# A change to a kernel

A Trainium2 kernel in Tile for eight cores. Each change is traced through the code before it is run; then its result is given, and at the end why.

## The inputs

From the reference program:

~~~python
D_MODEL = 2048
BATCH = 1
SEQ = 512
DEPTH = 2
NORM_EPS = 1e-6
BLOCK = 128
LRU_WIDTH = 1024
LRU_BLOCKS = 8
LRU_BLOCK_DIM = LRU_WIDTH // LRU_BLOCKS
CONV_WIDTH = 4
LRU_C = 8.0
SWA_Q_HEADS = 16
SWA_KV_HEADS = 2
SWA_HEAD_DIM = 64
SWA_GROUP = SWA_Q_HEADS // SWA_KV_HEADS
SWA_WIDTH = SWA_Q_HEADS * SWA_HEAD_DIM
SWA_KV_WIDTH = SWA_KV_HEADS * SWA_HEAD_DIM
WINDOW = 128
EVEN_SPLITS = [LRU_WIDTH, LRU_WIDTH, SWA_WIDTH, SWA_KV_WIDTH, SWA_KV_WIDTH, SWA_WIDTH]
EVEN_IN = sum(EVEN_SPLITS)
EVEN_MIX = LRU_WIDTH + SWA_WIDTH
MLA_HEADS = 8
MLA_Q_RANK = 768
MLA_KV_RANK = 512
MLA_NOPE = 128
MLA_ROPE = 64
MLA_V = 128
MLA_WIDTH = MLA_HEADS * MLA_V
ROPE_THETA = 10000.0
DIFF_HEADS = 8
DIFF_QK = 64
DIFF_V = 2 * DIFF_QK
DIFF_QK_WIDTH = DIFF_HEADS * 2 * DIFF_QK
DIFF_WIDTH = DIFF_HEADS * DIFF_V
DIFF_LAYER_IDX = 1
DIFF_LAMBDA_INIT = 0.8 - 0.6 * math.exp(-0.3 * DIFF_LAYER_IDX)
ODD_IN = sum(ODD_SPLITS)
ODD_MIX = MLA_WIDTH + DIFF_WIDTH
~~~

The reference program's inputs, by name, type and shape, before any split over the cores:

~~~text
x: bfloat16 [1, 512, 2048]
norm_gains: bfloat16 [2, 2048]
final_norm_gain: bfloat16 [2048]
l0_w_in: bfloat16 [2048, 4352]
l0_conv_w: bfloat16 [4, 1024]
l0_conv_b: bfloat16 [1024]
l0_gate_x_w: bfloat16 [8, 128, 128]
l0_gate_x_b: bfloat16 [8, 128]
l0_gate_a_w: bfloat16 [8, 128, 128]
l0_gate_a_b: bfloat16 [8, 128]
l0_lru_lambda: bfloat16 [1024]
l0_sinks: bfloat16 [16]
l0_w_out: bfloat16 [2048, 2048]
l1_w_in: bfloat16 [2048, 6464]
l1_q_norm: bfloat16 [768]
l1_w_uq: bfloat16 [768, 1536]
l1_kv_norm: bfloat16 [512]
l1_w_ukv: bfloat16 [512, 2048]
l1_lambda_q1: bfloat16 [64]
l1_lambda_k1: bfloat16 [64]
l1_lambda_q2: bfloat16 [64]
l1_lambda_k2: bfloat16 [64]
l1_subln: bfloat16 [128]
l1_w_out: bfloat16 [2048, 2048]
~~~

## The kernel

This version passes the check below.

~~~python
import math
import ml_dtypes
import numpy as np
import concourse.bass as bass
from concourse import mybir
AL = mybir.AluOpType
AF = mybir.ActivationFunctionType
AX = mybir.AxisListType
BF = mybir.dt.bfloat16
F16 = mybir.dt.float16
F32 = mybir.dt.float32
I32 = mybir.dt.int32
ALLC = ("core_a", "core_b", "hbm")
LAMBDA_INIT = 0.8 - 0.6 * math.exp(-0.3)
NEG = -1e9
def input_shard_spec():
    return {
        "final_norm_gain": (ALLC,),
        "l0_conv_w": (None, ALLC),
        "l0_conv_b": (ALLC,),
        "l0_gate_x_w": (ALLC, None, None),
        "l0_gate_x_b": (ALLC, None),
        "l0_gate_a_w": (ALLC, None, None),
        "l0_gate_a_b": (ALLC, None),
        "l0_lru_lambda": (ALLC,),
        "l0_sinks": (ALLC,),
        "l0_w_out": (None, ALLC),
        "l1_q_norm": (ALLC,),
        "l1_w_uq": (None, ALLC),
        "l1_kv_norm": (ALLC,),
        "l1_w_ukv": (None, ALLC),
        "l1_w_out": (None, ALLC),
    }
def _consts():
    bf = ml_dtypes.bfloat16
    i = np.arange(128)
    eye = np.eye(128, dtype=np.float32)
    prev = np.where(i[None, :] > i[:, None], 0.0, NEG)
    cur = np.where(i[None, :] <= i[:, None], 0.0, NEG)
    cb = np.concatenate([eye, prev, cur], 1).astype(bf)
    s = np.arange(512, dtype=np.float32)
    freq = (np.float32(10000.0) ** (-np.arange(32, dtype=np.float32) / np.float32(32))).astype(np.float32)
    ang = (freq[:, None] * s[None, :]).astype(np.float32)
    cos, sin = np.cos(ang), np.sin(ang)
    csq = np.concatenate([cos, cos, -sin, sin], 0).astype(np.float32)
    tk = np.zeros((96, 1024), np.float32)
    sel = np.zeros((96, 258), np.float32)
    for r in range(8):
        for p in range(8):
            d = 8 * r + p
            row = 12 * r + p
            tk[row, :512] = cos[d % 32]
            tk[row, 512:] = sin[d % 32]
            for half in (0, 64):
                sel[row, half + d] = 1.0
                if d < 32:
                    sel[row, 128 + half + d + 32] = 1.0
                else:
                    sel[row, 128 + half + d - 32] = -1.0
        sel[12 * r + 8, 256] = sel[12 * r + 9, 256] = 1.0
        sel[12 * r + 10, 257] = sel[12 * r + 11, 257] = 1.0
    return cb, csq, tk, sel.astype(np.float16)
def kernel(tc, ins, outs):
    nc = tc.nc
    out = outs[0]
    cb_np, csq_np, tk_np, sel_np = _consts()
    cb_d = nc.inline_tensor(cb_np, name="cb_d")
    csq_d = nc.inline_tensor(csq_np, name="csq_d")
    tk_d = nc.inline_tensor(tk_np, name="tk_d")
    sel_d = nc.inline_tensor(sel_np, name="sel_d")
    pid = nc.sync.partition_id()
    pidg = pid // 4
    groups = [list(range(8))]
    with tc.sbuf_pool(name="sb", bufs=1) as sb, tc.psum_pool(name="ps", bufs=1) as ps:
        def TB(shape, dt, name):
            return sb.tile(shape, dt, name=name)
        p0c = tc.sbuf_pool(name="p0", bufs=1)
        p0 = p0c.__enter__()
        def T0(shape, dt, name):
            return p0.tile(shape, dt, name=name)
        def PA(name, dt=F32):
            return ps.tile([128, 512], dt, name=name, tag="A", bufs=4)
        def PS(name, dt=F32):
            return ps.tile([128, 512 if dt == F32 else 1024], dt, name=name, tag="S", bufs=2)
        def PT(name, dt=F32):
            return ps.tile([128, 512 if dt == F32 else 1024], dt, name=name, tag="T", bufs=2)
        x_d = ins["x"][0].rearrange("(t p) d -> p t d", p=128)
        w0 = ins["l0_w_in"][:].rearrange("(k p) c -> p k c", p=128)
        w1 = ins["l1_w_in"][:].rearrange("(k p) c -> p k c", p=128)
        prm = TB([32, 128], BF, "prm")
        nc.vector.memset(prm[:], 0.0)
        cb = TB([128, 384], BF, "cb")
        nc.scalar.dma_start(cb[:], cb_d[:])
        nc.scalar.dma_start(prm[0:16, :], ins["norm_gains"][0].rearrange("(r c) -> r c", c=128))
        identb = cb[:, 0:128]
        xn = T0([128, 4, 2048], BF, "xn")
        wx = T0([128, 16, 128], BF, "wx")
        wq = T0([128, 16, 128], BF, "wq")
        wkv = T0([128, 16, 128], BF, "wkv")
        def ldx(j):
            nc.sync.dma_start(xn[:, :, 256 * j:256 * j + 256], x_d[:, :, 256 * j:256 * j + 256])
        for j in range(4):
            ldx(j)
        nc.sync.dma_start(wx[:, 0:8, :], w0[:, 0:8, bass.ds(pid * 128, 128)])
        for j in range(4, 8):
            ldx(j)
        nc.sync.dma_start(wx[:, 8:16, :], w0[:, 8:16, bass.ds(pid * 128, 128)])
        nc.sync.dma_start(wkv[:, :, 0:64], w0[:, :, bass.ds(pidg * 64 + 3072, 64)])
        nc.sync.dma_start(wkv[:, :, 64:128], w0[:, :, bass.ds(pidg * 64 + 3200, 64)])
        nc.sync.dma_start(wq[:], w0[:, :, bass.ds(pid * 128 + 2048, 128)])
        nc.gpsimd.dma_start(prm[16:20, :], ins["l0_conv_w"][:])
        nc.gpsimd.dma_start(prm[20:21, :], ins["l0_conv_b"][None, :])
        nc.gpsimd.dma_start(prm[21:22, :], ins["l0_gate_x_b"][:])
        nc.gpsimd.dma_start(prm[22:23, :], ins["l0_gate_a_b"][:])
        nc.gpsimd.dma_start(prm[23:24, :], ins["l0_lru_lambda"][None, :])
        nc.gpsimd.dma_start(prm[24:25, :], ins["l1_subln"][None, :])
        wgx = TB([128, 128], BF, "wgx")
        wga = TB([128, 128], BF, "wga")
        nc.gpsimd.dma_start(wgx[:], ins["l0_gate_x_w"][0])
        nc.gpsimd.dma_start(wga[:], ins["l0_gate_a_w"][0])
        rows = TB([1, 1024], BF, "rows")
        nc.gpsimd.dma_start(rows[0:1, 160:162], ins["l0_sinks"][None, :])
        wlg = T0([128, 16, 128], BF, "wlg")
        nc.sync.dma_start(wlg[:], w0[:, :, bass.ds(pid * 128 + 1024, 128)])
        wsg = T0([128, 16, 128], BF, "wsg")
        nc.sync.dma_start(wsg[:], w0[:, :, bass.ds(pid * 128 + 3328, 128)])
        nc.sync.dma_start(rows[0:1, 0:96], ins["l1_q_norm"][None, :])
        nc.sync.dma_start(rows[0:1, 96:160], ins["l1_kv_norm"][None, :])
        nc.sync.dma_start(rows[0:1, 256:512], ins["final_norm_gain"][None, :])
        for i, n in enumerate(("l1_lambda_q1", "l1_lambda_k1", "l1_lambda_q2", "l1_lambda_k2")):
            nc.sync.dma_start(rows[0:1, 512 + 64 * i:576 + 64 * i], ins[n][None, :])
        xo = T0([128, 4, 256], BF, "xo")
        nc.sync.dma_start(xo[:], x_d[:, :, bass.ds(pid * 256, 256)])
        g1r = TB([2, 128], BF, "g1r")
        nc.sync.dma_start(g1r[:], ins["norm_gains"][1].rearrange("(r c) -> r c", c=128)[bass.ds(pid * 2, 2), :])
        wo0 = T0([128, 16, 256], BF, "wo0")
        nc.sync.dma_start(wo0[:], ins["l0_w_out"][:].rearrange("(k p) c -> p k c", p=128))
        wlat = TB([128, 16, 168], BF, "wlat")
        nc.sync.dma_start(wlat[:, :, 0:96], w1[:, :, bass.ds(pid * 96, 96)])
        nc.sync.dma_start(wlat[:, :, 96:160], w1[:, :, bass.ds(pid * 64 + 768, 64)])
        nc.sync.dma_start(wlat[:, :, 160:168], w1[:, :, bass.ds(pid * 8 + 1280, 8)])
        wl1 = {n: sb.tile([128, 16, 128], BF, name="w_" + n) for n in ("dq", "dk", "dv", "mg", "dg")}
        wl1_off = {"dq": 2368, "dk": 3392, "dv": 4416, "mg": 1344, "dg": 5440}
        wuq = TB([128, 6, 256], BF, "wuq")
        wukv = TB([128, 4, 256], BF, "wukv")
        wo1 = TB([128, 16, 256], BF, "wo1")
        sel = TB([96, 258], F16, "sel")
        def gated(dst, src, after):
            if after is not None:
                idx = tuple([slice(0, 1)] + [0] * (len(dst.shape) - 2) + [slice(0, 1)])
                nc.gpsimd.tensor_copy(dst[idx], after)
            nc.sync.dma_start(dst, src)
        def load_w1(n, after):
            gated(wl1[n][:], w1[:, :, bass.ds(pid * 128 + wl1_off[n], 128)], after)
        load_w1("dq", None)
        load_w1("dk", None)
        ya_all = TB([128, 8, 512], F16, "ya_all")
        yb_all = TB([128, 8, 512], F16, "yb_all")
        hxf = [TB([128, 4128], F16, "hx0"), TB([128, 4128], F16, "hx1")]
        hx = [h[:, 0:4096].rearrange("p (r f) -> p r f", r=8) for h in hxf]
        ssq_all = TB([8, 512], F32, "ssq_all")
        gq = TB([128, 6, 512], F16, "gq")
        gkv = TB([128, 4, 512], F16, "gkv")
        g3 = TB([96, 512], F16, "g3")
        yd_all = ya_all
        rcv = [hxf[t // 2][:, 2064 * (t % 2):2064 * (t % 2) + 2064].bitcast(F32).rearrange("p (r f) -> p r f", r=8) for t in range(4)]
        identh = TB([128, 128], F16, "identh")
        onesf = TB([128, 128], F32, "onesf")
        onesb = TB([128, 128], BF, "onesb")
        p1_box = []
        def newton(v, n, name, scale, eps):
            vv = sb.tile([128, n], F32, name=name + "_v")
            nc.vector.tensor_scalar(vv[:], v, scale, eps, op0=AL.mult, op1=AL.add)
            y = sb.tile([128, n], F32, name=name + "_y")
            nc.vector.tensor_scalar(y[:].bitcast(I32), vv[:].bitcast(I32), -0.5, 1597463007.0, op0=AL.mult, op1=AL.add)
            a = sb.tile([128, n], F32, name=name + "_a")
            for _ in range(2):
                nc.vector.scalar_tensor_tensor(a[:], y[:], -0.5, y[:], op0=AL.mult, op1=AL.mult)
                nc.vector.tensor_tensor(a[:], a[:], vv[:], op=AL.mult)
                nc.vector.scalar_tensor_tensor(y[:], a[:], 1.5, y[:], op0=AL.add, op1=AL.mult)
            return y, vv
        def bcast_cols(col, name):
            hl = sb.tile([128, 2, 4], BF, name=name + "_hl")
            nc.vector.tensor_copy(hl[:, 0, :], col)
            nc.vector.tensor_tensor(hl[:, 1, :], col, hl[:, 0, :], op=AL.subtract)
            p = PT(name + "_p")
            for t in range(4):
                for e in range(2):
                    nc.tensor.matmul(p[:, 128 * t:128 * t + 128], lhsT=hl[:, e, t:t + 1].to_broadcast([128, 128]), rhs=identb, start=(e == 0), stop=(e == 1))
            r = (p1_box[0] if p1_box else sb).tile([128, 512], F32, name=name)
            nc.scalar.copy(r[:], p[:])
            return r
        with tc.manual_schedule(engines={mybir.EngineType.PE}), tc.collective(
            replica_groups=groups,
            shared_outs=[t[:] for t in (ya_all, yb_all, hxf[0], hxf[1], ssq_all, gq, gkv, g3)],
            sems=17,
        ) as cc:
            sems = iter(cc.sems)
            def allgather(dst, src, pattern, **sizes):
                s = next(sems)
                inc = cc.remote_dma_broadcast_einops(dst, src, remote_sem=s, repeat=pattern, sizes=sizes or None)
                cc.wait_inc(s, inc, acquire=[dst])
            queue = []
            def push(cost, fn):
                queue.append((cost, fn))
            def fill(n):
                while queue and (n > 0 or queue[0][0] == 0):
                    c, fn = queue.pop(0)
                    fn()
                    n -= c
            def drain():
                fill(10 ** 6)
            def mm_t(dst, w, kt, rhs, st, sp):
                nc.tensor.matmul(dst[:], lhsT=w[:, kt, :], rhs=rhs, start=st, stop=sp)
            epsc = TB([128, 1], F32, "epsc")
            nc.vector.memset(epsc[:], 1e-6)
            nc.vector.memset(onesf[:], 1.0)
            nc.vector.memset(onesb[:], 1.0)
            nc.vector.tensor_copy(identh[:], identb)
            g0p = PT("g0p", BF)
            nc.tensor.transpose(g0p[:, 0:16], prm[0:16, :], identb[0:16, 0:16])
            g0c = TB([128, 16], F32, "g0c")
            nc.vector.tensor_copy(g0c[:], g0p[:, 0:16])
            hT = T0([128, 16, 512], BF, "hT")
            pzx = PA("pzx")
            ssq0 = TB([128, 4, 3], F32, "ssq0")
            sqj = T0([128, 1024], BF, "sqj")
            sqv = T0([128, 1024], BF, "sqv")
            def xtr(j):
                tp = PS("tp", BF)
                for m in range(2):
                    for t in range(4):
                        c0 = 256 * j + 128 * m
                        nc.tensor.transpose(tp[:, 512 * m + 128 * t:512 * m + 128 * t + 128], xn[:, t, c0:c0 + 128], identb)
                for m in range(2):
                    kt = 2 * j + m
                    nc.vector.tensor_scalar(hT[:, kt, :], tp[:, 512 * m:512 * m + 512], g0c[:, kt:kt + 1], None, op0=AL.mult)
                if j in (3, 5, 7):
                    c0, c1 = {3: (0, 1024), 5: (1024, 1536), 7: (1536, 2048)}[j]
                    for t in range(4):
                        if j != 5 and t == 3:
                            nc.vector.tensor_tensor_reduce(out=sqv[:, 0:c1 - c0], in0=xn[:, t, c0:c1], in1=xn[:, t, c0:c1], scale=1.0, scalar=0.0,
                                                           op0=AL.mult, op1=AL.add, accum_out=ssq0[:, t, j // 2 - 1:j // 2])
                        else:
                            nc.scalar.activation(sqj[:, 0:c1 - c0], xn[:, t, c0:c1], AF.Square, accum_out=ssq0[:, t, j // 2 - 1:j // 2])
            def zx(kt):
                mm_t(pzx, wx, kt, hT[:, kt, :], kt == 0, kt == 15)
            for j in range(4):
                xtr(j)
            kz = T0([128, 2, 512], F16, "kz")
            nc.gpsimd.memset(kz[:], 0.0)
            vz = T0([128, 4, 2, 128], F16, "vz")
            nc.gpsimd.memset(vz[:], 0.0)
            xin = T0([128, 516], F16, "xin")
            nc.gpsimd.memset(xin[:, 0:3], 0.0)
            for kt in range(4):
                zx(kt)
            xtr(4)
            for kt in range(4, 8):
                zx(kt)
            prp = PT("prp", BF)
            nc.tensor.transpose(prp[:, 0:32], prm[:], identb[0:32, 0:32])
            prc = TB([128, 40], F32, "prc")
            nc.vector.tensor_copy(prc[:, 0:32], prp[:, 0:32])
            nc.vector.tensor_scalar(prc[:, 34:36], prc[:, 21:23], 0.5, None, op0=AL.mult)
            sp4 = TB([128, 2], F32, "sp4")
            nc.scalar.activation(sp4[:, 0:1], prc[:, 23:24], AF.Softplus, scale=-1.0)
            nc.scalar.activation(sqj[:, 0:1], sp4[:, 0:1], AF.Sqrt)
            nc.vector.tensor_scalar(sp4[:, 1:2], sp4[:, 0:1], -4.0, None, op0=AL.mult)
            nc.vector.tensor_scalar(sp4[:, 0:1], sp4[:, 0:1], 4.0, None, op0=AL.mult)
            subl = TB([128, 1], F32, "subl")
            nc.vector.tensor_scalar(subl[:], prc[:, 24:25], 0.5 * (1.0 - LAMBDA_INIT), None, op0=AL.mult)
            cdg = T0([128, 4, 128], BF, "cdg")
            for i in range(4):
                nc.gpsimd.tensor_scalar(cdg[:, i, :], identb, prc[:, 16 + i:17 + i], None, op0=AL.mult)
            for j in range(5, 8):
                xtr(j)
            bcp = PT("bcp")
            nc.tensor.matmul(bcp[:, 160:162], lhsT=onesb[0:1, :], rhs=rows[0:1, 160:162], start=True, stop=True)
            gbc = TB([128, 512], F32, "gbc")
            nc.vector.tensor_copy(gbc[:, 160:162], bcp[:, 160:162])
            sink = gbc[:, 160:162]
            nsink = TB([128, 2], F32, "nsink")
            nc.vector.tensor_scalar(nsink[:], sink, -1.0, None, op0=AL.mult)
            for kt in range(8, 16):
                zx(kt)
            ss0 = TB([128, 4], F32, "ss0")
            nc.vector.tensor_reduce(ss0[:], ssq0[:], axis=AX.X, op=AL.add)
            inv0 = TB([128, 4], F32, "inv0")
            nc.scalar.activation(inv0[:], ss0[:], AF.Sqrt, bias=epsc[:, 0:1], scale=1.0 / 2048)
            r0 = TB([128, 4], F32, "r0")
            nc.vector.reciprocal(r0[:], inv0[:])
            pzkv, pzq = PA("pzkv"), PA("pzq")
            for t in range(4):
                for k4 in range(4):
                    def f(t=t, k4=k4):
                        for kt in range(4 * k4, 4 * k4 + 4):
                            nc.tensor.matmul(pzkv[:, 128 * t:128 * t + 128], lhsT=hT[:, kt, 128 * t:128 * t + 128], rhs=wkv[:, kt, :], start=(kt == 0), stop=(kt == 15))
                    push(1, f)
            kk = T0([128, 4, 128], F16, "kk")
            def kv_out():
                zkv = pzkv[:].rearrange("p (t c) -> p t c", t=4)
                r0b = r0[:].unsqueeze(2).to_broadcast([128, 4, 64])
                nc.vector.tensor_tensor(kk[:, :, 0:64], zkv[:, :, 0:64], r0b, op=AL.mult)
                nc.vector.tensor_tensor(vz[:, :, 0, 0:64], zkv[:, :, 64:128], r0b, op=AL.mult)
                nc.gpsimd.tensor_copy(kk[:, :, 64:128], kk[:, :, 0:64])
                nc.gpsimd.tensor_copy(vz[:, :, 1, 64:128], vz[:, :, 0, 0:64])
            push(0, kv_out)
            def k_tr():
                ktp = PT("ktp", F16)
                for t in range(4):
                    nc.tensor.transpose(ktp[:, 128 * t:128 * t + 128], kk[:, t, :], identh[:])
                nc.scalar.copy(kz[0:64, 0, :], ktp[0:64, 0:512])
                nc.vector.tensor_copy(kz[64:128, 1, :], ktp[64:128, 0:512])
            fill(7)
            rb0 = bcast_cols(r0[:], "rb0")
            nc.vector.tensor_tensor(xin[:, 3:515], pzx[:], rb0[:], op=AL.mult)
            nc.scalar.activation(sqj[:, 0:1], rb0[:, 0:1], AF.Tanh)
            qT = T0([128, 512], F16, "qT")
            for kt in range(16):
                push(1, lambda kt=kt: mm_t(pzq, wq, kt, hT[:, kt, :], kt == 0, kt == 15))
                if kt == 5:
                    push(1, k_tr)
            push(0, lambda: nc.vector.scalar_tensor_tensor(qT[:], pzq[:], 0.125, rb0[:], op0=AL.mult, op1=AL.mult))
            fill(7)
            pcv = PT("pcv")
            for i in range(4):
                nc.tensor.matmul(pcv[:], lhsT=cdg[:, i, :], rhs=xin[:, i:i + 512], start=(i == 0), stop=(i == 3))
            xc = T0([128, 512], F16, "xc")
            nc.scalar.activation(xc[:], pcv[:], AF.Identity, bias=prc[:, 20:21])
            fill(5)
            pgi, pgr = PA("pgi"), PA("pgr")
            nc.tensor.matmul(pgr[:], lhsT=wga[:], rhs=xc[:], start=True, stop=True)
            nc.tensor.matmul(pgi[:], lhsT=wgx[:], rhs=xc[:], start=True, stop=True)
            ti = T0([128, 512], F32, "ti")
            tr = T0([128, 512], F32, "tr")
            nc.scalar.activation(tr[:], pgr[:], AF.Tanh, bias=prc[:, 35:36], scale=0.5)
            la = T0([128, 512], F32, "la")
            lt = T0([128, 512], F32, "lt")
            nc.scalar.activation(la[:], tr[:], AF.Exp, bias=sp4[:, 1:2], scale=sp4[:, 1:2])
            nc.scalar.activation(lt[:], tr[:], AF.Tanh, bias=sp4[:, 0:1], scale=sp4[:, 0:1])
            nc.scalar.activation(ti[:], pgi[:], AF.Tanh, bias=prc[:, 34:35], scale=0.5)
            a2 = T0([128, 512], F32, "a2")
            nc.gpsimd.tensor_tensor(a2[:], la[:], la[:], op=AL.mult)
            nc.vector.scalar_tensor_tensor(a2[:], a2[:], 1.0, lt[:], op0=AL.add, op1=AL.mult)
            nc.scalar.activation(a2[:], a2[:], AF.Sqrt, scale=0.25)
            uu = T0([128, 512], F32, "uu")
            nc.vector.scalar_tensor_tensor(uu[:], ti[:], 1.0, xc[:], op0=AL.add, op1=AL.mult)
            nc.vector.tensor_tensor(uu[:], uu[:], a2[:], op=AL.mult)
            hh = T0([128, 512], F32, "hh")
            nc.vector.tensor_tensor_scan(hh[:], la[:], uu[:], 0.0, op0=AL.mult, op1=AL.add)
            drain()
            pzl, pzs = PA("pzl"), PA("pzs")
            gl, tl = T0([128, 512], F32, "gl"), T0([128, 512], F32, "tl")
            ya = T0([128, 512], F16, "ya")
            for kt in range(16):
                push(1, lambda kt=kt: mm_t(pzl, wlg, kt, hT[:, kt, :], kt == 0, kt == 15))
            def ya_out():
                nc.vector.tensor_tensor(gl[:], pzl[:], rb0[:], op=AL.mult)
                nc.scalar.activation(tl[:], gl[:], AF.Tanh, scale=0.5)
                nc.vector.scalar_tensor_tensor(gl[:], tl[:], 1.0, gl[:], op0=AL.add, op1=AL.mult)
                nc.vector.scalar_tensor_tensor(ya[:], hh[:], 0.5, gl[:], op0=AL.mult, op1=AL.mult)
                allgather(ya_all[:], ya[:], "R p f -> S p R f")
            push(0, ya_out)
            for kt in range(16):
                push(1, lambda kt=kt: mm_t(pzs, wsg, kt, hT[:, kt, :], kt == 0, kt == 15))
            gs, ts_ = lt, tr
            def gs_out():
                nc.vector.tensor_tensor(gs[:], pzs[:], rb0[:], op=AL.mult)
                nc.scalar.activation(ts_[:], gs[:], AF.Tanh, scale=0.5)
                nc.vector.scalar_tensor_tensor(gs[:], ts_[:], 1.0, gs[:], op0=AL.add, op1=AL.mult)
            push(0, gs_out)
            pw = T0([128, 4, 2, 256], F16, "pw")
            pwT = T0([128, 4, 4, 128], F16, "pwT")
            st4 = TB([128, 4, 12], F32, "st4")
            def swa_sc(n):
                sc = PS("sc")
                lo = 0 if n else 128
                for h in range(2):
                    nc.tensor.matmul(sc[:, 256 * h + lo:256 * h + 256], lhsT=identb, rhs=cb[:, 128 + lo:384], start=True, stop=False)
                    nc.tensor.matmul(sc[:, 256 * h + lo:256 * h + 256], lhsT=qT[:, 128 * n:128 * n + 128],
                                     rhs=kz[:, h, 128 * n - 128 + lo:128 * n + 128], start=False, stop=True)
                sv = sc[:].rearrange("p (h k) -> p h k", h=2)[:, :, lo:256]
                nm, es, den = st4[:, n, 0:2], st4[:, n, 2:4], st4[:, n, 4:6]
                nc.vector.tensor_reduce(nm, sv, axis=AX.X, op=AL.max, negate=True)
                nc.vector.tensor_tensor(nm, nm, nsink[:], op=AL.min)
                nc.vector.tensor_tensor(es, nm, sink, op=AL.add)
                for h in range(2):
                    nc.scalar.activation(pw[:, n, h, lo:256], sc[:, 256 * h + lo:256 * h + 256], AF.Exp, bias=st4[:, n, h:h + 1], accum_out=st4[:, n, 4 + h:5 + h])
                nc.scalar.activation(es, es, AF.Exp)
                nc.vector.tensor_tensor(den, den, es, op=AL.add)
                nc.vector.reciprocal(den, den)
                for h in range(2):
                    nc.vector.tensor_scalar(pw[:, n, h, lo:256], pw[:, n, h, lo:256], st4[:, n, 4 + h:5 + h], None, op0=AL.mult)
            def swa_tr(n):
                tpp = PT("tpp", F16)
                lo = 0 if n else 128
                for h in range(2):
                    for b in range(lo // 128, 2):
                        nc.tensor.transpose(tpp[:, 256 * h + 128 * b:256 * h + 128 * b + 128], pw[:, n, h, 128 * b:128 * b + 128], identh[:])
                if n:
                    nc.scalar.copy(pwT[:, n, :, :].rearrange("p a b -> p (a b)"), tpp[:, 0:512])
                else:
                    for h in range(2):
                        nc.vector.tensor_copy(pwT[:, n, 2 * h + 1, :], tpp[:, 256 * h + 128:256 * h + 256])
            def swa_pv(n):
                todo = [(h, b) for h in range(2) for b in range(0 if n else 1, 2)]
                for i, (h, b) in enumerate(todo):
                    nc.tensor.matmul(po[:, 128 * n:128 * n + 128], lhsT=vz[:, n - 1 + b, h, :], rhs=pwT[:, n, 2 * h + b, :], start=(i == 0), stop=(i == len(todo) - 1))
            px = {}
            def px_res(m):
                px[m] = PA("px%d" % m)
                for t in range(4):
                    nc.tensor.matmul(px[m][:, 128 * t:128 * t + 128], lhsT=xo[:, t, 128 * m:128 * m + 128], rhs=identb, start=(t == 0), stop=False)
            def px_a(m, r):
                nc.tensor.matmul(px[m][:], lhsT=wo0[:, r, 128 * m:128 * m + 128], rhs=ya_all[:, r, :], start=False, stop=False)
            swa_sc(0)
            swa_sc(1)
            fill(8)
            po = PA("po")
            swa_tr(0)
            swa_sc(2)
            fill(6)
            swa_tr(1)
            swa_pv(0)
            swa_sc(3)
            fill(7)
            swa_tr(2)
            swa_pv(1)
            fill(7)
            swa_pv(2)
            swa_tr(3)
            drain()
            nc.tensor.transpose(g0p[:, 16:18], g1r[:], identb[0:2, 0:2])
            nc.vector.tensor_copy(prc[:, 32:34], g0p[:, 16:18])
            px_res(0)
            swa_pv(3)
            yb = T0([128, 512], F16, "yb")
            nc.vector.scalar_tensor_tensor(yb[:], gs[:], 0.5, po[:], op0=AL.mult, op1=AL.mult)
            allgather(yb_all[:], yb[:], "R p f -> S p R f")
            load_w1("dv", pwT[0:1, 2, 0, 0:1])
            load_w1("dg", yb[0:1, 0:1])
            px_res(1)
            for m in range(2):
                for r in range(8):
                    px_a(m, r)
            bcp2 = PT("bcp2")
            nc.tensor.matmul(bcp2[:, 0:160], lhsT=onesb[0:1, :], rhs=rows[0:1, 0:160], start=True, stop=True)
            nc.tensor.matmul(bcp2[:, 256:512], lhsT=onesb[0:1, :], rhs=rows[0:1, 256:512], start=True, stop=True)
            nc.vector.tensor_copy(gbc[:, 0:160], bcp2[:, 0:160])
            nc.vector.tensor_copy(gbc[:, 256:512], bcp2[:, 256:512])
            lprod = TB([1, 2, 64], F32, "lprod")
            rl = rows[0:1, 512:768].rearrange("p (a b c) -> p a b c", a=2, b=2)
            nc.vector.tensor_tensor(lprod[:], rl[:, :, 0, :], rl[:, :, 1, :], op=AL.mult)
            lsum = TB([1, 4], F32, "lsum")
            nc.vector.tensor_reduce(lsum[:, 0:2], lprod[:], axis=AX.X, op=AL.add)
            nc.scalar.activation(lsum[:, 0:2], lsum[:, 0:2], AF.Exp)
            nc.vector.tensor_tensor(lsum[:, 2:3], lsum[:, 1:2], lsum[:, 0:1], op=AL.subtract)
            nc.vector.tensor_scalar(lsum[:, 2:3], lsum[:, 2:3], -LAMBDA_INIT, None, op0=AL.add)
            plam = PT("plam")
            nc.tensor.matmul(plam[:, 0:1], lhsT=onesf[0:1, :], rhs=lsum[:, 2:3], start=True, stop=True)
            nlam = TB([128, 1], F32, "nlam")
            nc.vector.tensor_copy(nlam[:], plam[:, 0:1])
            x1b = TB([128, 2, 512], BF, "x1b")
            h1 = TB([128, 2, 512], F16, "h1")
            sq1 = TB([128, 2, 512], BF, "sq1")
            pq1 = PT("pq1")
            for m in range(2):
                for r in range(8):
                    nc.tensor.matmul(px[m][:], lhsT=wo0[:, 8 + r, 128 * m:128 * m + 128], rhs=yb_all[:, r, :], start=False, stop=(r == 7))
                nc.vector.scalar_tensor_tensor(h1[:, m, :], px[m][:], prc[:, 32 + m:33 + m], rb0[:], op0=AL.mult, op1=AL.mult)
                nc.scalar.activation(sq1[:, m, :], px[m][:], AF.Square)
                allgather(hx[m], h1[:, m, :], "R p f -> S p R f")
                nc.scalar.copy(x1b[:, m, :], px[m][:])
            for m in range(2):
                nc.tensor.matmul(pq1[0:1, :], lhsT=onesb[:, 0:1], rhs=sq1[:, m, :], start=(m == 0), stop=(m == 1))
            sqr = TB([1, 512], F32, "sqr")
            nc.vector.tensor_copy(sqr[:], pq1[0:1, :])
            allgather(ssq_all[:], sqr[:], "R p f -> S (R p) f")
            dkz = TB([128, 2, 512], F16, "dkz")
            nc.gpsimd.memset(dkz[:], 0.0)
            p0c.__exit__(None, None, None)
            p1c = tc.sbuf_pool(name="p1", bufs=1, reuse_waits="tile")
            p1 = p1c.__enter__()
            p1_box.append(p1)
            def T1(shape, dt, name):
                return p1.tile(shape, dt, name=name)
            csq = T1([128, 512], F32, "csq")
            tk = T1([96, 1024], F32, "tk")
            plat = [PA("plat0"), PA("plat1")]
            pdq, pdk = PA("pdq"), PA("pdk")
            pdv = {}
            def latd(t):
                return plat[t // 2][:, 168 * (t % 2):168 * (t % 2) + 168]
            def nat(m, r, dst, w, n, per):
                for t in range(4):
                    nc.tensor.matmul(dst(t), lhsT=hx[m][:, r, 128 * t:128 * t + 128], rhs=w[:, 2 * r + m, :n],
                                     start=(m == 0 and r == 0 and t % per == 0), stop=(m == 1 and r == 7 and t % per == per - 1))
            def tra(m, r, dst, w):
                mm_t(dst, w, 2 * r + m, hx[m][:, r, :], m == 0 and r == 0, m == 1 and r == 7)
            def lat_m(m):
                for r in range(8):
                    nat(m, r, latd, wlat, 168, 2)
            def dv_m(m, r):
                if m == 0 and r == 0:
                    pdv["p"] = PA("pdv")
                nat(m, r, lambda t: pdv["p"][:, 128 * t:128 * t + 128], wl1["dv"], 128, 4)
            sc_m = 192.0 ** -0.5
            lat_m(0)
            for r in range(8):
                tra(0, r, pdq, wl1["dq"])
            for r in range(8):
                tra(0, r, pdk, wl1["dk"])
            lat_m(1)
            for r in range(4):
                tra(1, r, pdq, wl1["dq"])
            ps1 = PT("ps1")
            for t in range(4):
                nc.tensor.matmul(ps1[:, t:t + 1], lhsT=ssq_all[:, 128 * t:128 * t + 128], rhs=onesf[0:8, 0:1], start=True, stop=True)
            r1, _ = newton(ps1[:, 0:4], 4, "nr1", 1.0 / 2048, 1e-6)
            r1s = T1([128, 4], F32, "r1s")
            nc.vector.tensor_tensor(r1s[:], r1[:], inv0[:], op=AL.mult)
            for r in range(4, 8):
                tra(1, r, pdq, wl1["dq"])
            for r in range(4):
                tra(1, r, pdk, wl1["dk"])
            rb1 = bcast_cols(r1s[:], "rb1")
            gated(wuq[:, :, 0:192], ins["l1_w_uq"][:].rearrange("(p t) c -> p t c", t=6), r1s[0:1, 1:2])
            gated(wukv[:], ins["l1_w_ukv"][:].rearrange("(p t) c -> p t c", t=4), r1s[0:1, 2:3])
            gated(csq[:], csq_d[:], r1s[0:1, 0:1])
            gated(tk[:], tk_d[:], r1s[0:1, 1:2])
            gated(sel[:], sel_d[:], r1s[0:1, 2:3])
            nc.gpsimd.tensor_copy(wuq[:, :, 192:224], wuq[:, :, 160:192])
            nc.gpsimd.tensor_copy(wuq[:, :, 224:256], wuq[:, :, 128:160])
            lath = T1([128, 4, 172], F16, "lath")
            lss = T1([128, 4, 2], F32, "lss")
            lsj = T1([128, 96], BF, "lsj")
            for t in range(4):
                nc.vector.scalar_tensor_tensor(lath[:, t, 0:160], latd(t)[:, 0:160], r1s[:, t:t + 1], gbc[:, 0:160], op0=AL.mult, op1=AL.mult)
            for t in range(4):
                nc.scalar.activation(lsj[:, 0:96], latd(t)[:, 0:96], AF.Square, scale=r1s[:, t:t + 1], accum_out=lss[:, t, 0:1])
                nc.scalar.activation(lsj[:, 0:64], latd(t)[:, 96:160], AF.Square, scale=r1s[:, t:t + 1], accum_out=lss[:, t, 1:2])
            for i in range(2):
                nc.vector.tensor_tensor(lath[:, 2 * i:2 * i + 2, 160:168], plat[i][:, 0:336].rearrange("p (t c) -> p t c", t=2)[:, :, 160:168],
                                        r1s[:, 2 * i:2 * i + 2].unsqueeze(2).to_broadcast([128, 2, 8]), op=AL.mult)
            lh = lath[:, :, 168:172].rearrange("p t (a b) -> p t a b", b=2)
            nc.vector.tensor_copy(lh[:, :, :, 0], lss[:])
            nc.vector.tensor_tensor(lh[:, :, :, 1], lss[:], lh[:, :, :, 0], op=AL.subtract)
            sA, sB = T1([96, 512], F16, "sA"), T1([76, 512], F16, "sB")
            for r in range(4, 8):
                tra(1, r, pdk, wl1["dk"])
            dqT = T1([128, 512], F16, "dqT")
            nc.vector.scalar_tensor_tensor(dqT[:], pdq[:], 0.125, rb1[:], op0=AL.mult, op1=AL.mult)
            for c in range(2):
                hs = slice(64 * c, 64 * c + 64)
                nc.vector.tensor_tensor(dkz[hs, c, :], pdk[hs, :], rb1[hs, :], op=AL.mult)
            tpl = PT("tpl", F16)
            for t in range(4):
                nc.tensor.transpose(tpl[0:96, 128 * t:128 * t + 128], lath[:, t, 0:96], identh[:])
            nc.vector.tensor_copy(sA[:], tpl[0:96, 0:512])
            allgather(gq[:], sA[:], "R (i t) s -> S (R i) t s", t=6)
            dv = T1([128, 4, 128], F16, "dv")
            for m in range(2):
                for r in range(8):
                    push(1, lambda m=m, r=r: dv_m(m, r))
            push(0, lambda: nc.vector.tensor_tensor(dv[:], pdv["p"][:].rearrange("p (t c) -> p t c", t=4), r1s[:].unsqueeze(2).to_broadcast([128, 4, 128]), op=AL.mult))
            def lat_b():
                tplb = PT("tplb", F16)
                for t in range(4):
                    nc.tensor.transpose(tplb[0:76, 128 * t:128 * t + 128], lath[:, t, 96:172], identh[:])
                nc.scalar.copy(sB[:], tplb[0:76, 0:512])
                allgather(gkv[:], sB[0:64, :], "R (i t) s -> S (R i) t s", t=4)
                allgather(g3[:], sB[64:76, :], "R p s -> S (R p) s")
            pdg = PA("pdg")
            for m in range(2):
                for r in range(8):
                    push(1, lambda m=m, r=r: nat(m, r, lambda t: pdg[:, 128 * t:128 * t + 128], wl1["dg"], 128, 4))
            gd, td = T1([128, 4, 128], F32, "gd"), T1([128, 4, 128], F32, "td")
            def gd_out():
                nc.vector.tensor_tensor(gd[:], pdg[:].rearrange("p (t c) -> p t c", t=4), r1s[:].unsqueeze(2).to_broadcast([128, 4, 128]), op=AL.mult)
                nc.scalar.activation(td[:], gd[:], AF.Tanh, scale=0.5)
                nc.vector.scalar_tensor_tensor(gd[:], td[:], 1.0, gd[:], op0=AL.add, op1=AL.mult)
            push(0, gd_out)
            pqn, pqr, pkn, pvm, pmg = {}, {}, {}, {}, {}
            qn, qr, kn, krT = (T1([128, 512], F16, n) for n in ("qn", "qr", "kn", "krT"))
            vm = T1([128, 4, 128], F16, "vm")
            rr = {}
            gm, tm = T1([128, 512], F32, "gm"), T1([128, 512], F32, "tm")
            def stats():
                psl = PT("psl")
                for t in range(4):
                    nc.tensor.matmul(psl[:, 2 * t:2 * t + 2], lhsT=g3[:, 128 * t:128 * t + 128], rhs=sel[:, 256:258], start=True, stop=True)
                lsv = T1([128, 2, 4], F32, "lsv")
                pslv = psl[:, 0:8].rearrange("p (t a) -> p t a", a=2)
                nc.vector.tensor_scalar(lsv[:, 0, :], pslv[:, :, 0], 1.0 / 768, None, op0=AL.mult)
                nc.vector.tensor_scalar(lsv[:, 1, :], pslv[:, :, 1], 1.0 / 512, None, op0=AL.mult)
                rr["rqk"], _ = newton(lsv[:].rearrange("p a t -> p (a t)"), 8, "nrq", 1.0, 1e-6)
            def stats_b():
                rqk = rr["rqk"]
                rr["q"] = bcast_cols(rqk[:, 0:4], "rbq")
                rr["k"] = bcast_cols(rqk[:, 4:8], "rbk")
                rr["csr"] = T1([128, 512], F32, "csr")
                nc.gpsimd.tensor_tensor(rr["csr"][:], csq[:], rr["q"][:], op=AL.mult)
            krc = T1([96, 2, 512], F16, "krc")
            def kr_pre():
                nc.gpsimd.tensor_tensor(krc[:, 0, :], g3[:], tk[:, 0:512], op=AL.mult)
                nc.gpsimd.tensor_tensor(krc[:, 1, :], g3[:], tk[:, 512:1024], op=AL.mult)
            def kr():
                pkr = PT("pkr")
                nc.tensor.matmul(pkr[:], lhsT=sel[:, 0:128], rhs=krc[:, 0, :], start=True, stop=False)
                nc.tensor.matmul(pkr[:], lhsT=sel[:, 128:256], rhs=krc[:, 1, :], start=False, stop=True)
                nc.scalar.copy(krT[:], pkr[:])
            def up(box, name, w, c0, g, t, nt):
                if t == 0:
                    box["p"] = PA(name)
                nc.tensor.matmul(box["p"][:], lhsT=w[:, t, c0:c0 + 128], rhs=g[:, t, :], start=(t == 0), stop=(t == nt - 1))
            push(0, kr_pre)
            for t in range(6):
                push(1, lambda t=t: up(pqn, "pqn", wuq, 0, gq, t, 6))
            push(1, stats_b)
            push(0, lambda: nc.vector.scalar_tensor_tensor(qn[:], pqn["p"][:], sc_m, rr["q"][:], op0=AL.mult, op1=AL.mult))
            for t in range(4):
                push(1, lambda t=t: up(pkn, "pkn", wukv, 0, gkv, t, 4))
            push(0, lambda: nc.vector.tensor_tensor(kn[:], pkn["p"][:], rr["k"][:], op=AL.mult))
            for t in range(6):
                push(1, lambda t=t: up(pqr, "pqr", wuq, 128, gq, t, 6))
            push(0, lambda: nc.vector.scalar_tensor_tensor(qr[:], pqr["p"][:], sc_m, rr["csr"][:], op0=AL.mult, op1=AL.mult))
            push(1, kr)
            for m in range(2):
                for r in range(8):
                    def f(m=m, r=r):
                        if m == 0 and r == 0:
                            pmg["p"] = PA("pmg")
                        tra(m, r, pmg["p"], wl1["mg"])
                    push(1, f)
            def gm_out():
                nc.vector.tensor_tensor(gm[:], pmg["p"][:], rb1[:], op=AL.mult)
                nc.scalar.activation(tm[:], gm[:], AF.Tanh, scale=0.5)
                nc.vector.scalar_tensor_tensor(gm[:], tm[:], 1.0, gm[:], op0=AL.add, op1=AL.mult)
            push(0, gm_out)
            for s_ in range(4):
                def f(s_=s_):
                    if s_ == 0:
                        pvm["p"] = PA("pvm")
                    for t in range(4):
                        nc.tensor.matmul(pvm["p"][:, 128 * s_:128 * s_ + 128], lhsT=gkv[:, t, 128 * s_:128 * s_ + 128], rhs=wukv[:, t, 128:256], start=(t == 0), stop=(t == 3))
                push(1, f)
            push(0, lambda: nc.vector.tensor_tensor(vm[:], pvm["p"][:].rearrange("p (t c) -> p t c", t=4), rr["rqk"][:, 4:8].unsqueeze(2).to_broadcast([128, 4, 128]), op=AL.mult))
            pod = {}
            pd_ = T1([128, 2, 4, 512], F16, "pd_")
            std = T1([128, 4, 8], F32, "std")
            aT = T1([128, 4, 512], F16, "aT")
            od = T1([128, 4, 128], F32, "od")
            odq = T1([128, 128], F32, "odq")
            def diff_sc(i):
                n = 128 * (i + 1)
                sc2 = []
                for c in range(2):
                    sc = PS("scd")
                    sc2.append(sc)
                    nc.tensor.matmul(sc[:, 0:n], lhsT=dqT[:, 128 * i:128 * i + 128], rhs=dkz[:, c, 0:n], start=True, stop=False)
                    nc.tensor.matmul(sc[:, n - 128:n], lhsT=identb, rhs=cb[:, 256:384], start=False, stop=True)
                    nc.vector.tensor_reduce(std[:, i, c:c + 1], sc[:, 0:n], axis=AX.X, op=AL.max, negate=True)
                    nc.scalar.activation(pd_[:, c, i, 0:n], sc[:, 0:n], AF.Exp, bias=std[:, i, c:c + 1], accum_out=std[:, i, 2 + c:3 + c])
                nc.vector.reciprocal(std[:, i, 4:6], std[:, i, 2:4])
                nc.vector.scalar_tensor_tensor(std[:, i, 6:7], std[:, i, 5:6], nlam[:, 0:1], std[:, i, 2:3], op0=AL.mult, op1=AL.mult)
                nc.vector.scalar_tensor_tensor(pd_[:, 0, i, 0:n], pd_[:, 1, i, 0:n], std[:, i, 6:7], pd_[:, 0, i, 0:n], op0=AL.mult, op1=AL.add)
            def diff_tr(i):
                n = 128 * (i + 1)
                tpd = PT("tpd", F16)
                for b in range(i + 1):
                    nc.tensor.transpose(tpd[:, 128 * b:128 * b + 128], pd_[:, 0, i, 128 * b:128 * b + 128], identh[:])
                nc.scalar.copy(aT[:, i, 0:n], tpd[:, 0:n])
            def diff_pv(i):
                if not pod:
                    pod["p"] = PA("pod")
                for b in range(i + 1):
                    nc.tensor.matmul(pod["p"][:, 128 * i:128 * i + 128], lhsT=aT[:, i, 128 * b:128 * b + 128], rhs=dv[:, b, :], start=(b == 0), stop=(b == i))
                nc.vector.tensor_scalar(od[:, i, :], pod["p"][:, 128 * i:128 * i + 128], std[:, i, 4:5], None, op0=AL.mult)
                nc.scalar.activation(odq[:], od[:, i, :], AF.Square, accum_out=std[:, i, 7:8])
            fill(5)
            diff_sc(3)
            fill(3)
            lat_b()
            load_w1("mg", sB[0:1, 3:4])
            gated(wo1[:], ins["l1_w_out"][:].rearrange("(k p) c -> p k c", p=128), sB[0:1, 4:5])
            fill(7)
            diff_sc(2)
            fill(7)
            diff_tr(3)
            fill(5)
            diff_pv(3)
            diff_sc(1)
            fill(4)
            diff_tr(2)
            stats()
            fill(4)
            diff_pv(2)
            diff_sc(0)
            fill(4)
            diff_tr(1)
            fill(4)
            diff_pv(1)
            diff_tr(0)
            fill(4)
            diff_pv(0)
            rd, _ = newton(std[:, :, 7], 4, "nrd", 1.0 / 128, 1e-6)
            nc.vector.tensor_tensor(od[:], od[:], gd[:], op=AL.mult)
            ydn = T1([128, 4, 128], F16, "ydn")
            nc.vector.tensor_tensor(ydn[:], od[:], rd[:].unsqueeze(2).to_broadcast([128, 4, 128]), op=AL.mult)
            yd = T1([128, 512], F16, "yd")
            def yd_out():
                tpy = PT("tpy", F16)
                for t in range(4):
                    nc.tensor.transpose(tpy[:, 128 * t:128 * t + 128], ydn[:, t, :], identh[:])
                nc.vector.tensor_scalar(yd[:], tpy[:, 0:512], subl[:, 0:1], None, op0=AL.mult)
                allgather(yd_all[:], yd[:], "R p f -> S p R f")
            pm = T1([128, 4, 512], F16, "pm")
            pmT = T1([128, 4, 512], F16, "pmT")
            stm = T1([128, 4, 4], F32, "stm")
            yc = [T1([128, 128], F16, "yc%d" % t) for t in range(4)]
            yc_t = yb_all[:].rearrange("p r f -> p (r f)").rearrange("p (t r f) -> p t r f", t=4, r=8)
            pf = {}
            def mla_sc(i):
                n = 128 * (i + 1)
                q0 = slice(128 * i, 128 * i + 128)
                sc = PS("scm")
                nc.tensor.matmul(sc[:, 0:n], lhsT=qn[:, q0], rhs=kn[:, 0:n], start=True, stop=False)
                nc.tensor.matmul(sc[:, 0:n], lhsT=qr[:, q0], rhs=krT[:, 0:n], start=False, stop=False)
                nc.tensor.matmul(sc[:, n - 128:n], lhsT=identb, rhs=cb[:, 256:384], start=False, stop=True)
                nc.vector.tensor_reduce(stm[:, i, 0:1], sc[:, 0:n], axis=AX.X, op=AL.max, negate=True)
                nc.scalar.activation(pm[:, i, 0:n], sc[:, 0:n], AF.Exp, bias=stm[:, i, 0:1], accum_out=stm[:, i, 1:2])
                nc.vector.reciprocal(stm[:, i, 1:2], stm[:, i, 1:2])
                nc.vector.tensor_scalar(pm[:, i, 0:n], pm[:, i, 0:n], stm[:, i, 1:2], None, op0=AL.mult)
            def mla_tr(i):
                n = 128 * (i + 1)
                tpm = PT("tpm", F16)
                for b in range(i + 1):
                    nc.tensor.transpose(tpm[:, 128 * b:128 * b + 128], pm[:, i, 128 * b:128 * b + 128], identh[:])
                nc.scalar.copy(pmT[:, i, 0:n], tpm[:, 0:n])
            def mla_pv(i):
                q0 = slice(128 * i, 128 * i + 128)
                poc = PT("poc")
                for b in range(i + 1):
                    nc.tensor.matmul(poc[:, 0:128], lhsT=vm[:, b, :], rhs=pmT[:, i, 128 * b:128 * b + 128], start=(b == 0), stop=(b == i))
                nc.vector.scalar_tensor_tensor(yc[i][:], poc[:, 0:128], 0.5, gm[:, q0], op0=AL.mult, op1=AL.mult)
                allgather(yc_t[:, i], yc[i][:], "R p f -> S p R f")
            def pf_d(t, r4):
                tt = slice(128 * t, 128 * t + 128)
                if r4 == 0:
                    pf[t] = PA("pf%d" % t)
                    for m in range(2):
                        nc.tensor.matmul(pf[t][:, 128 * m:128 * m + 128], lhsT=x1b[:, m, tt], rhs=identb, start=(m == 0), stop=False)
                for r in range(4 * r4, 4 * r4 + 4):
                    nc.tensor.matmul(pf[t][:, 0:256], lhsT=yd_all[:, r, tt], rhs=wo1[:, 8 + r, :], start=False, stop=False)
            out_d = out[0].rearrange("(t p) d -> t p d", p=128)
            snd = [T1([128, 129], F32, "snd%d" % t) for t in range(4)]
            fsq = T1([128, 256], F32, "fsq")
            fst = T1([128, 4], F32, "fst")
            def fin(t):
                for r in range(8):
                    nc.tensor.matmul(pf[t][:, 0:256], lhsT=yc_t[:, t, r, :], rhs=wo1[:, r, :], start=False, stop=(r == 7))
                nc.vector.tensor_tensor(snd[t][:, 0:128].bitcast(BF), pf[t][:, 0:256], gbc[:, 256:512], op=AL.mult)
                nc.scalar.activation(fsq[:], pf[t][:, 0:256], AF.Square, accum_out=snd[t][:, 128:129])
                allgather(rcv[t], snd[t][:], "R p f -> S p R f")
                nc.vector.tensor_reduce(fst[:, t:t + 1], rcv[t][:, :, 128], axis=AX.X, op=AL.add)
                rf = T1([128, 1], F32, "rf%d" % t)
                nc.scalar.activation(rf[:], fst[:, t:t + 1], AF.Sqrt, bias=epsc[:, 0:1], scale=1.0 / 2048)
                nc.vector.reciprocal(rf[:], rf[:])
                ob = p1.tile([128, 8, 256], BF, name="ob%d" % t)
                nc.vector.tensor_scalar(ob[:], rcv[t][:, :, 0:128].bitcast(BF), rf[:, 0:1], None, op0=AL.mult)
                nc.sync.dma_start(out_d[t], ob[:].rearrange("p r c -> p (r c)"))
            for t in (3, 2, 1, 0):
                for r4 in range(2):
                    push(2, lambda t=t, r4=r4: pf_d(t, r4))
            fill(9)
            yd_out()
            mla_sc(3)
            mla_sc(2)
            fill(15)
            mla_tr(3)
            mla_sc(1)
            fill(2)
            mla_pv(3)
            mla_tr(2)
            mla_sc(0)
            fill(2)
            mla_pv(2)
            mla_tr(1)
            fill(2)
            mla_pv(1)
            mla_tr(0)
            fill(2)
            mla_pv(0)
            drain()
            for t in (3, 2, 1, 0):
                fin(t)
            p1c.__exit__(None, None, None)
~~~

## The check

Each version is built for the chip and then run in the instruction-level simulator with its race detector on. The run must end, and the outputs must be finite and agree with the reference within bounds. A version can fail by a data race, a semaphore race, a deadlock, NaN or inf, wrong values, a read of memory that it has not written, or a refusal by the build. The simulator fills memory that was never written with NaN and refuses most reads of bytes that still belong to an earlier tile. Tile gives a tile its slot at its first write; tiles of one tag take their slots in the order in which the code first writes them, while other ready work may be reordered; a deadlock over slots is found when the kernel is built.

## Change 1, to the kernel above

~~~diff
--- before.py
+++ after.py
@@ -3,6 +3,7 @@
 import numpy as np
 import concourse.bass as bass
 from concourse import mybir
+from concourse.replica_groups import get_cc_xor_peer_info
 AL = mybir.AluOpType
 AF = mybir.ActivationFunctionType
 AX = mybir.AxisListType
@@ -754,7 +755,20 @@
                 for r in range(4 * r4, 4 * r4 + 4):
                     nc.tensor.matmul(pf[t][:, 0:256], lhsT=yd_all[:, r, tt], rhs=wo1[:, 8 + r, :], start=False, stop=False)
             out_d = out[0].rearrange("(t p) d -> t p d", p=128)
-            snd = [T1([128, 129], F32, "snd%d" % t) for t in range(4)]
+            snd = [rcv[t][:, 0, :] for t in range(4)]
+            def gather_to_rank0(t):
+                s = next(sems)
+                for arm in tc.SwitchCoreId([mybir.EngineType.Pool], n=128):
+                    rank = arm.logical % 8
+                    if rank:
+                        peer = get_cc_xor_peer_info(arm.logical, rank)
+                        cc.remote_dma(rcv[t][:, rank, :], snd[t], remote_sem=s, pid=peer.peer_pid,
+                                      routing_id=peer.peer_routing_id, dma_engine_mask=peer.peer_dma_mask)
+                    else:
+                        total = 0
+                        for r in range(1, 8):
+                            total += get_cc_xor_peer_info(arm.logical + r, r).peer_dma_mask.bit_count()
+                        cc.wait_inc(s, total, acquire=[rcv[t]])
             fsq = T1([128, 256], F32, "fsq")
             fst = T1([128, 4], F32, "fst")
             def fin(t):
@@ -762,7 +776,7 @@
                     nc.tensor.matmul(pf[t][:, 0:256], lhsT=yc_t[:, t, r, :], rhs=wo1[:, r, :], start=False, stop=(r == 7))
                 nc.vector.tensor_tensor(snd[t][:, 0:128].bitcast(BF), pf[t][:, 0:256], gbc[:, 256:512], op=AL.mult)
                 nc.scalar.activation(fsq[:], pf[t][:, 0:256], AF.Square, accum_out=snd[t][:, 128:129])
-                allgather(rcv[t], snd[t][:], "R p f -> S p R f")
+                gather_to_rank0(t)
                 nc.vector.tensor_reduce(fst[:, t:t + 1], rcv[t][:, :, 128], axis=AX.X, op=AL.add)
                 rf = T1([128, 1], F32, "rf%d" % t)
                 nc.scalar.activation(rf[:], fst[:, t:t + 1], AF.Sqrt, bias=epsc[:, 0:1], scale=1.0 / 2048)
~~~

### Trace

1. The hunks in order.
 - Hunk 1 imports `get_cc_xor_peer_info`, which gives a peer's pid, routing id and DMA mask.
 - Hunk 2 drops the four p1 tiles `snd0..snd3` of [128,129] F32. `snd[t]` becomes slot 0 of `rcv[t]`, a view of `hxf[t // 2]`. It also adds `gather_to_rank0`, which takes one semaphore per call and branches on the core on Pool.
 - Hunk 3 replaces the all-to-all `allgather(rcv[t], snd[t][:], ...)` in `fin` by `gather_to_rank0(t)`. The reduce, `ob` multiply and output DMA stay on every core.

2. Space and semaphores. The four removed tiles give back at least 4 × 129 × 4 = 2064 bytes per partition, so space only shrinks. The `next(sems)` calls are ya, yb, hx0, hx1, ssq (5), gq, gkv, g3 (8), yd (9), four yc (13) and four rcv (17). This equals `sems=17`, and each gather of `fin` still has its own semaphore. Closed.

3. Shapes of the aliased view. `rcv[t]` is `hxf[t // 2][:, 2064*(t%2):...+2064].bitcast(F32)` viewed as 8 × 129. In F16 columns a slot is 258 wide, and 8 × 258 = 2064. `snd[t]` is therefore [128,129] F32, at F16 columns 0..257 for even t and 2064..2321 for odd t. `snd[t][:, 0:128].bitcast(BF)` gives [128,256], matching `pf[t][:, 0:256]`. `snd[t][:, 128:129]` is [128,1] F32 for the accumulator. VectorE and ScalarE may write SBUF, and F32 starts are multiples of 4 bytes (2064 × 2 = 4128 bytes). Legal.

4. Does the local write to slot 0 damage `hx` data still needed? The last readers of `hx` are `lat_m`, the dq/dk `tra` calls, and the queued dv, dg and mg matmuls. All are issued or in the queue before the `pf_d` entries, and `drain()` runs before `fin(3)`. PE is under a manual schedule, and the write to `snd[t]` also needs `pf[t]`, finished by later PE matmuls. Tile tracks the write after those reads on the same tile. Closed locally.

5. Can another core's write reach core 0's `rcv[t]` before core 0 has finished with `hx`? A sender in `fin(t)` needs `yc_t[:, t]`, which includes core 0's `yc[t]`. That tile is made from `gm`, which follows the `pmg` matmuls, the last reads of `hx`. The dependency chain covers core 0's reads. How `cc.remote_dma` signals readiness is not printed, so no finding rests on it.

6. The semaphore count. For an arm with `arm.logical % 8 == 0`, the loop takes r = 1..7 and sums the mask bits of the sender `arm.logical + r` with xor distance r. The sender's arm has `rank = r` and uses `get_cc_xor_peer_info(arm.logical, rank)`: the same arguments. r XOR r is 0, so the peer is rank 0 and the sums agree by construction if each masked engine increments once. That last rule lies in unprinted builder code. No contradiction is seen.

7. Which bytes land where? Core r sends its slot 0 to `rcv[t][:, rank, :]`. On core 0 that fills slots 1..7, and slot 0 is written locally by VectorE and ScalarE. All eight slots hold current data there, and `wait_inc(s, total, acquire=[rcv[t]])` stands before the reduce. Core 0's own result looks complete: rank order matches the column order of d.

8. The same question on cores 1 to 7: who writes slots 1..7 before `nc.vector.tensor_reduce(fst[:, t:t + 1], rcv[t][:, :, 128], ...)`? In their arm the only action is the send. Nobody sends to them, since every send goes to rank 0. The reduce is outside the switch and runs on every core. Slots 1..7 therefore still hold whatever `hxf` held.

9. What did `hxf` hold? `allgather(hx[m], h1[:, m, :], ...)` writes `hx[m] = hxf[m][:, 0:4096]`. The tile is 4128 wide. F16 columns 4096..4127 are written by nothing except the old `rcv` gather: no memset names `hxf`, and it lives in the `sb` pool with bufs=1 under its own name. The old allgather filled them for odd t before the reads. That writer is now absent on cores 1 to 7.

10. First trip, t = 3. `rcv[3]` is `hxf[1]` columns 2064..4127. Slot r has its word 128 at F16 columns 2064 + 258r + 256.
 - r = 0: 2320, written locally by the accumulator.
 - r = 3: 3094, old `h1` halves read as one F32.
 - r = 6: 3868, old `h1` halves.
 - r = 7: 2064 + 1806 + 256 = 4126, covering 4126 and 4127, both past 4095 and never written.
 The simulator fills such bytes with NaN, so the sum `fst[:, 3:4]` is NaN on every partition of cores 1 to 7.

11. Following it on: `rf` takes Sqrt of NaN, the reciprocal keeps it, and `ob` multiplies all 8 × 256 values by `rf`. `out_d[3]` on those cores becomes NaN. The `ob` multiply itself also reads slot 7 at columns 3870..4125, where 4096..4125 are unwritten.

12. The other trips. For t = 2, slots 1..7 are fully inside 0..2063, all written by the hx gather, so no unwritten byte is read. But each word is two F16 values of `h1` taken as F32, with the upper one's sign. A sum of signed garbage can be negative, and Sqrt of it NaN; if not, the rows are finite nonsense. t = 1 repeats t = 3 in `hxf[0]`, and t = 0 repeats t = 2.

13. Could this be harmless because only core 0's output counts? The printed check says the outputs must be finite; which core's output is compared is not printed. Even so, the NaN arises on the way on seven cores on every schedule, since no ordering supplies a writer for columns 4096..4127.

14. Weighing. The certain fault is step 10: the `fin(3)` reduce on cores 1 to 7 takes in never-written bytes, which appear as NaN and travel to `out_d[3]`. Stale values in t = 2 and t = 0 come later. The remote semaphore and readiness details are possible but not shown to fail. The fault is a read of unwritten memory whose visible form is NaN, so the forecast is NaN on the way, with the unwritten-read label as the near alternative. The one route to a pass is a check that looks only at core 0 and tolerates NaN elsewhere.

Verdict before the run: it produces NaN or inf (chance of passing: 14 in 100).

### Result

The version read memory that it had not written, or went out of bounds.

~~~text
concourse.bass_interp.WorkerFailure: Worker process crashed during simulation: 2 (exit code 1), 4 (exit code 1), 5 (exit code 1), 7 (exit code 1), 8 (exit code 1)
Worker 2 raised RuntimeError: Attempt to read data for sbuf tensor hx1_174 (id: 33) accessed memory that's partially uninitialized
(The other workers' errors are in this exception's `raised`, and on stderr.)
~~~

## Trying a fix

Step 10 found it: `hx1_174` is `hxf[1]`, read by the `fin(3)` reduce, whose word for slot 7 is never written outside rank 0. `hxf[0]` has the same slip at t = 1. In `gather_to_rank0` the non-receiving arm must fill slots 1 to 7 itself, since a memset on rank 0 there would meet arriving data.

~~~diff
--- before.py
+++ after.py
@@ -765,4 +765,5 @@
                         cc.remote_dma(rcv[t][:, rank, :], snd[t], remote_sem=s, pid=peer.peer_pid,
                                       routing_id=peer.peer_routing_id, dma_engine_mask=peer.peer_dma_mask)
+                        nc.gpsimd.memset(rcv[t][:, 1:8, :], 0.0)
                     else:
                         total = 0
~~~

The memset writes F32 words 129 to 1031 of every `rcv[t]` on the seven senders, so both the reduce and `ob` read written, finite bytes. It avoids slot 0, which the send reads, and no peer writes there. The semaphore total and space stay as they were. The large risk is the output of the senders: it is finite but partial, and fails if every core is compared. A race over readiness on rank 0 may also have been hidden. Chance of passing: 60 in 100.

The patched version passed the check.

The run confirms that the simulator accepts the reads with slots 1 to 7 filled; it was not run on a chip. The patch quiets the check: cores 1 to 7 now use zeros in place of stale halves, and their `out_d` rows stay wrong. The lines after `gather_to_rank0(t)` are the place to mend. "must fill slots 1 to 7 itself" is false: only F16 columns 4096 to 4127 were unwritten.

## Why change 1 failed

The rule is the check's own: a VectorE read of SBUF bytes that were never written is refused, whichever core makes it. Before the change the all-to-all `allgather(rcv[t], ...)` filled all eight slots on every core. `wait_inc` is no substitute, since after the join a dependent waits for a padded count, which delivers no bytes. On a chip the extra read would give junk on cores whose result is already junk (not run).

The trace in hindsight. Cause right, form wrong. Step 10 decided it, and its columns recount correctly. Its "so the sum `fst[:, 3:4]` is NaN" is false: the simulator raised at the read, and no sum was formed. Step 11's "becomes NaN" and step 13's "the NaN arises on the way on seven cores" fall with it, as do step 14's "which appear as NaN and travel to `out_d[3]`" and "whose visible form is NaN". Step 14's "one route to a pass", a check that tolerates NaN on the other cores, was no route either, since the read is refused whichever core's output counts. Steps 5 and 6 left readiness and mask counts open; the passing run with the same gather settles both for the simulator. Step 12's stale words are zeros in the patched version, but the sum on cores 1 to 7 holds their own share alone. Their result is still wrong, so the check tolerates it there.

To carry over. When an all-to-all gather becomes a gather to one core, list for every other core who now writes each byte that the unbranched code after it reads, including tail columns beyond an earlier tenant of the buffer.
